# A change to a kernel

A Trainium2 kernel in raw Bass for eight cores. Each change is traced through the code before it is run; then its result is given, and at the end why.

## The inputs

From the reference program:

~~~python
D_MODEL = 1024
BATCH = 8
SEQ = 2048
DEPTH = 2
DEC_BATCH = 128
DEC_SEQ = 4
N_META = 16
D_MIX = D_MODEL
D_MLSTM = D_MIX // 2
D_LRU = D_MIX - D_MLSTM
MLSTM_HEADS = 4
MLSTM_HEAD_DIM = D_MLSTM // MLSTM_HEADS
LRU_BLOCKS = 8
LRU_BLOCK_DIM = D_LRU // LRU_BLOCKS
CONV_WIDTH = 4
LRU_C = 8.0
CHUNK = 64
D_FF = ((8 * D_MODEL // 3 + 127) // 128) * 128
EPS = 1e-6
SPLITS = [D_MLSTM, 2 * D_MLSTM, 3 * D_MLSTM, 4 * D_MLSTM, 4 * D_MLSTM + MLSTM_HEADS,
          4 * D_MLSTM + 2 * MLSTM_HEADS, 4 * D_MLSTM + 2 * MLSTM_HEADS + D_LRU]
D_IN = 4 * D_MLSTM + 2 * MLSTM_HEADS + 2 * D_LRU
def setup_inputs(seed: int = 0) -> dict:
    key = jax.random.key(seed)
    ks = jax.random.split(key, 40)
    f32 = jnp.float32
    def nrm(k, shape, scale):
        return jax.random.normal(k, shape, f32) * scale
    H, dh = MLSTM_HEADS, MLSTM_HEAD_DIM
    a_c = jax.random.uniform(ks[0], (DEPTH, D_LRU), f32, minval=0.9, maxval=0.999)
    s = a_c ** (1.0 / LRU_C)
    lru_lambda = jnp.log(s) - jnp.log1p(-s)
    b_gates = jnp.concatenate([nrm(ks[1], (DEPTH, H), 0.1),
                               3.0 + 3.0 * jax.random.uniform(ks[2], (DEPTH, H), f32)], axis=-1)
    return {
        'x_prompt': nrm(ks[3], (BATCH, SEQ, D_MODEL), 1.0),
        'x_sample': nrm(ks[4], (DEC_BATCH, DEC_SEQ, D_MODEL), 1.0),
        'state_mlstm_C': nrm(ks[5], (DEPTH, DEC_BATCH, H, dh, dh), 0.1),
        'state_mlstm_n': nrm(ks[6], (DEPTH, DEC_BATCH, H, dh), 0.5),
        'state_mlstm_m': nrm(ks[7], (DEPTH, DEC_BATCH, H), 1.0),
        'state_lru_h': nrm(ks[8], (DEPTH, DEC_BATCH, D_LRU), 0.5),
        'state_conv': nrm(ks[9], (DEPTH, DEC_BATCH, CONV_WIDTH - 1, D_LRU), 1.0),
        'meta_tokens': nrm(ks[10], (N_META, D_MODEL), 1.0),
        'g_ff1': 1.0 + nrm(ks[11], (DEPTH, D_MODEL), 0.02),
        'w_ff1_gate': nrm(ks[12], (DEPTH, D_MODEL, D_FF), D_MODEL ** -0.5),
        'w_ff1_up': nrm(ks[13], (DEPTH, D_MODEL, D_FF), D_MODEL ** -0.5),
        'w_ff1_down': nrm(ks[14], (DEPTH, D_FF, D_MODEL), D_FF ** -0.5),
        'g_mix': 1.0 + nrm(ks[15], (DEPTH, D_MODEL), 0.02),
        'w_in': nrm(ks[16], (DEPTH, D_MODEL, D_IN), D_MODEL ** -0.5),
        'b_gates': b_gates,
        'conv_w': nrm(ks[17], (DEPTH, CONV_WIDTH, D_LRU), CONV_WIDTH ** -0.5),
        'conv_b': nrm(ks[18], (DEPTH, D_LRU), 0.02),
        'w_rg_a': nrm(ks[19], (DEPTH, LRU_BLOCKS, LRU_BLOCK_DIM, LRU_BLOCK_DIM), LRU_BLOCK_DIM ** -0.5),
        'b_rg_a': nrm(ks[20], (DEPTH, D_LRU), 0.02),
        'w_rg_x': nrm(ks[21], (DEPTH, LRU_BLOCKS, LRU_BLOCK_DIM, LRU_BLOCK_DIM), LRU_BLOCK_DIM ** -0.5),
        'b_rg_x': nrm(ks[22], (DEPTH, D_LRU), 0.02),
        'lru_lambda': lru_lambda,
        'g_mlstm_out': 1.0 + nrm(ks[23], (DEPTH, D_MLSTM), 0.02),
        'g_lru_out': 1.0 + nrm(ks[24], (DEPTH, D_LRU), 0.02),
        'w_out': nrm(ks[25], (DEPTH, D_MIX, D_MODEL), D_MIX ** -0.5),
        'g_ff2': 1.0 + nrm(ks[26], (DEPTH, D_MODEL), 0.02),
        'w_ff2_gate': nrm(ks[27], (DEPTH, D_MODEL, D_FF), D_MODEL ** -0.5),
        'w_ff2_up': nrm(ks[28], (DEPTH, D_MODEL, D_FF), D_MODEL ** -0.5),
        'w_ff2_down': nrm(ks[29], (DEPTH, D_FF, D_MODEL), D_FF ** -0.5),
        'g_final': 1.0 + nrm(ks[30], (D_MODEL,), 0.02),
    }
~~~

## The kernel

This version passes the check below. Parts that the changes do not touch are left out, as marked.

~~~python
import math
import numpy as np
import concourse.bass as bass
import concourse.mybir as mybir
from concourse.bass_utils import run_bass_kernel_spmd
F32 = mybir.dt.float32
BF16 = mybir.dt.bfloat16
AF = mybir.ActivationFunctionType
ALU = mybir.AluOpType
AX = mybir.AxisListType.X
NCORES = 8
D = 1024
NKC = 8
SEQ = 2048
NMETA = 16
TP = NMETA + SEQ
# ... lines 17 to 19 left out
T = TP + NS
# ... lines 21 to 26 left out
DEPTH = 2
EPS = 1e-6
TILES = [(0, 512), (512, 512), (1024, 512), (1536, 512), (2048, 80)]
NTL = len(TILES)
CHUNKS = [(128 * c, 128) for c in range(16)] + [(2048, 16), (TP, NS)]
NCH = len(CHUNKS)
# ... lines 33 to 35 left out
NR8 = 5
# ... lines 37 to 56 left out
        self.done = sem
# ... lines 58 to 60 left out
    def tick(self, *label):
        self.n += 1
        if label:
            self.labels[label] = self.n
        return 1
    def note(self, *label):
        self.labels[label] = self.n
    def at(self, *label):
        return self.labels.get(label, 0)
    def wait_ge(self, sem, value):
        if value > self.passed.get(id(sem), 0):
            self.passed[id(sem)] = value
            self.e.wait_ge(sem, value)
class Slot:
    def __init__(self, sem):
        self.done = sem
        self.n = 0
    def tick(self):
        self.n += 1
        return 16
# ... lines 81 to 84 left out
def _emit(labels):
# ... lines 86 to 131 left out
    top = [nc.sbuf_base + (-nc.sbuf_base) % 64]
    def SB(nm, shp, dt=F32):
        n = 1
        for s in shp[1:]:
            n *= s
        n *= 2 if dt == BF16 else 4
        t = nc.alloc_sbuf_tensor_at(nm, list(shp), dt, offset=top[0])
        top[0] += n + (-n) % 32
        return t
    ps = [nc.alloc_psum_tensor(f"ps{i}", [128, 512], F32)[:] for i in range(4)]
    num = nc.alloc_psum_tensor("ps45", [128, 2, 512], F32)
    upd = nc.alloc_psum_tensor("ps67", [128, 2, 512], F32)
    ps += [num[:, 0, :], num[:, 1, :], upd[:, 0, :], upd[:, 1, :]]
    num4 = num[:, :, 0:258].rearrange("p g (h e) -> p g h e", e=129)
    upd4 = upd[:, :, 0:258].rearrange("p g (h e) -> p g h e", e=129)
    x = SB("x", [128, NKC, T])
    xn = SB("xn", [128, NKC, T], BF16)
# ... lines 149 to 155 stand in the diff
    tiny = SB("tiny", [128, 1])
    ones_f4 = SB("ones_f4", [H, 128])
    wg = SB("wg", [128, NKC, 36], BF16)
    rs = [SB("rs0", [128, 512]), SB("rs1", [128, 512])]
    wrg = SB("wrg", [128, 2, 4, 128], BF16)
    lruc = SB("lruc", [128, DEPTH, 16])
    stage0 = top[0]
# ... lines 163 to 168 left out
    top[0] = SBUF_END - 1024 - 1056 - 256
# ... lines 170 to 174 left out
    top[0] = stage0
    mixin = SB("m_mixin", [128, H, T], BF16)
    stage1 = top[0]
    top[0] = stage1
# ... lines 179 to 209 left out
    assert top[0] <= keep
    top[0] = qk_at[0]
    qd = [SB(f"s_qd{i}", [128, 16 * 65], BF16) for i in range(3)]
    qn = SB("s_qn", [128, H, 64], BF16)
    assert top[0] <= qk_at[1] - 2 * H * 80 * 2
    top[0] = rows_at
    qd.append(SB("s_qd3", [128, 16 * 65], BF16))
# ... lines 217 to 229 stand in the diff
    car = SB("l_car", [128, 4, 3])
    hcar = SB("l_hcar", [128, 4])
    php = SB("l_php", [128, 4])
    assert top[0] <= keep
# ... lines 234 to 240 left out
    def V(nm, l, j=0, n=1, rows=128):
        o = VOFF[(nm, l)] + j
        return vec[0:rows, o:o + n]
# ... lines 244 to 247 left out
    def w_lr(l, i):
        return l * 32 + 17 + i
    def w_s(l, i):
        return l * 32 + 15 + i
# ... lines 252 to 277 left out
    def lru_over(q, l):
        q.wait_ge(act.done, act.at("rsl", l, NTL - 1))
        q.wait_ge(dve.done, dve.at("yl", l, NTL - 1, 3))
# ... lines 281 to 300 left out
        c0, n = CHUNKS[c]
# ... lines 302 to 310 left out
    def turn(l, *use):
        if use not in turns[l]:
            turns[l].append(use)
        return ps[turns[l].index(use) % 8]
    def bank_freed(l, *use):
# ... lines 316 to 319 left out
        if kind == "px":
            return act.done, act.at("xes" if t == NTL - 1 else "xet", l, *turns[l][k][1:])
        if kind == "out":
            return dve.done, dve.at("xo", l, *turns[l][k][1:])
        if kind == "nmm":
# ... lines 325 to 337 stand in the diff
            pe.wait_ge(dve.done, dve.at("F+", key[0] - 1, 2 * NPC - 1))
        for kc in range(NKC):
            i = pe.e.matmul(pt[:, 0:n], lhsT=ones_b, rhs=xn[:, kc, c0:c0 + n], start=(kc == 0), stop=(kc == NKC - 1))
        i.then_inc(pe.done, pe.tick("nmm", key, ti))
    def before(l, f):
        return (l, 0) if f == 1 else (l - 1, 1)
# ... lines 344 to 350 stand in the diff
        return first + sum(20 * len(p) + 8 * NTL for p in GROUPS[:g])
    def ffn_freed(l, f, k):
# ... lines 353 to 361 left out
            return dve.done, dve.at("x+", l, f, g, k - 2 * U)
        if k % 2 == 1:
# ... lines 364 to 370 stand in the diff
            pe.wait_ge(dve.done, dve.at("xo", l, NTL - 1, NKC - 1))
        for g, pairs in enumerate(GROUPS):
# ... lines 373 to 375 left out
            for ti, (c0, n) in enumerate(TILES):
                for jl in range(nj):
                    jp, jj = pairs[jl // 2], jl % 2
# ... lines 379 to 383 left out
                    if g == 0 and jl == 0:
                        pe.wait_ge(dve.done, dve.at("xn", (l, f), ti))
# ... lines 386 to 423 left out
    def pe_gate_rows(l, t):
        c0, n = TILES[t]
# ... lines 426 to 428 left out
        pe.wait_ge(dve.done, dve.at("xn", (l, "mix"), t))
        for kc in range(NKC):
# ... lines 431 to 450 left out
        c0, n = TILES[t]
# ... lines 452 to 465 left out
        c0, n, t, lo, s = chunk(c)
# ... lines 467 to 475 left out
        c0, n, t, lo, s = chunk(c)
# ... lines 477 to 488 left out
        c0, n, t, lo, s = chunk(c)
# ... lines 490 to 495 left out
        c0, n, t, lo, s = chunk(c)
# ... lines 497 to 520 left out
        c0, n, t, lo, s = chunk(c)
# ... lines 522 to 531 left out
        c0, n, t, lo, s = chunk(c)
# ... lines 533 to 586 left out
    def pe_lru_in(l, t, cc):
        c0, n = TILES[t]
        wt = R8[w_lr(l, cc // 2) % NR8]
        o_ = (cc % 2) * 256
        px, py = turn(l, "px", t, cc), turn(l, "gelu", t, cc)
        pe.wait_ge(*r8_has(w_lr(l, cc // 2)))
        pe.wait_ge(*bank_freed(l, "px", t, cc))
        for kc in range(NKC):
            k = pe.e.matmul(px[:, 0:n], lhsT=wt[:, kc, o_:o_ + 128], rhs=xn[:, kc, c0:c0 + n], start=(kc == 0),
# ... lines 596 to 598 left out
        for kc in range(NKC):
            k = pe.e.matmul(py[:, 0:n], lhsT=wt[:, kc, o_ + 128:o_ + 256], rhs=xn[:, kc, c0:c0 + n], start=(kc == 0),
                            stop=(kc == NKC - 1))
        k.then_inc(pe.done, pe.tick("py", l, t, cc))
# ... lines 603 to 616 stand in the diff
        ph = turn(l, "rln", t)
        pe.wait_ge(*bank_freed(l, "rln", t))
        for cc in range(4):
            pe.wait_ge(act.done, act.at("sqh", l, t, cc))
            k = pe.e.matmul(ph[:, 0:n], lhsT=ones_b, rhs=xn[:, 4 + cc, c0:c0 + n], start=(cc == 0), stop=(cc == 3))
        k.then_inc(pe.done, pe.tick("hss", l, t))
    def pe_out(l, t, m):
        c0, n = TILES[t]
        wt = R8[w_out(l, m // 4) % NR8]
        pt = turn(l, "out", t, m)
        pe.wait_ge(*r8_has(w_out(l, m // 4)))
        pe.wait_ge(*bank_freed(l, "out", t, m))
        pe.wait_ge(dve.done, dve.at("yl", l, t, 3))
        for kc in range(NKC):
            k = pe.e.matmul(pt[:, 0:n], lhsT=wt[:, kc, (m % 4) * 128:(m % 4 + 1) * 128],
                            rhs=mixin[:, kc, c0:c0 + n] if kc < 4 else xn[:, kc - 4, c0:c0 + n], start=(kc == 0),
                            stop=(kc == NKC - 1))
        k.then_inc(pe.done, pe.tick("out", l, t, m))
        if t == NTL - 1 and m % 4 == 3:
# ... lines 636 to 659 stand in the diff
            pe_ffn(l, 0)
            pe_heads(l)
            pe_lru(l)
            pe_ffn(l, 1)
    def norm_before(key):
        l, f = key
        return (l, 0) if f == "mix" else ((l, "mix") if f == 1 else (l - 1, 1))
    def act_square(key, ti):
        c0, n = TILES[ti]
        if key[1] == 1:
            act.wait_ge(dve.done, dve.at("xo", key[0], ti, NKC - 1))
        elif key == (0, 0):
            act.wait_ge(d_x[ti].done, 16)
        else:
            l, f = (key[0], 0) if key[1] == "mix" else (key[0] - 1, 1)
            act.wait_ge(dve.done, dve.at("x+", l, f, LASTG, ti * NKC + NKC - 1))
        act.e.activation(out=xn[:, :, c0:c0 + n], in_=x[:, :, c0:c0 + n], func=AF.Square).then_inc(
            act.done, act.tick("sq", key, ti))
    def act_root(key, ti):
        c0, n = TILES[ti]
        b = ti % 2
        act.wait_ge(pe.done, pe.at("nmm", key, ti))
        if ti >= 2:
            act.wait_ge(dve.done, dve.at("xn", key, ti - 2))
        elif key != (0, 0):
            act.wait_ge(dve.done, dve.at("xn", norm_before(key), NTL - 1 - b))
        act.e.activation(out=rs[b][:, 0:n], in_=norm_bank(key, ti)[:, 0:n], func=AF.Ln, scale=1.0 / D,
                         bias=epsc[:, 0:1]).then_inc(act.done, act.tick("nln", key, ti))
        act.wait_ge(act.done, act.n)
# ... lines 689 to 695 stand in the diff
            nj = 2 * len(pairs)
            b0 = ffn_base(l, f, g)
            for ti, (c0, n) in enumerate(TILES):
                for jl in range(nj):
                    u = ti * nj + jl
                    if g == 0 and leads(l, f) and ti + 1 < NTL and jl == 0:
                        act_square((l, f), ti + 1)
# ... lines 703 to 711 left out
                    act.e.activation(out=sg[u % 2][:, 0:n], in_=ps[(b0 + 2 * u) % 7][:, 0:n], func=AF.Silu).then_inc(
# ... lines 713 to 715 left out
        for ti in range(NTL):
# ... lines 717 to 762 left out
    def act_q(l, t, h):
        n = TILES[t][1]
        act.wait_ge(pe.done, pe.at("pq", l, t, h))
        if t >= 2:
            act.wait_ge(pe.done, pe.at("num", l, 4 * t - 5))
# ... lines 768 to 800 left out
    def act_num_squares(l, c):
        n = chunk(c)[1]
        act.wait_ge(pe.done, pe.at("num", l, c))
# ... lines 804 to 808 left out
        c0, n, t, lo, s = chunk(c)
# ... lines 810 to 813 left out
    def act_heads(l):
        states_over(act, l)
        act.wait_ge(pe.done, pe.at("gmm", l, 0))
        act.e.mul(out=nbf[:], in_=V("b_f", l, rows=H), mul=-1.0).then_inc(act.done, act.tick())
# ... lines 818 to 851 left out
    def act_lru_copy(l, t, cc):
        c0, n = TILES[t]
        npr = min(n, TP - c0)
        px = turn(l, "px", t, cc)
        act.wait_ge(pe.done, pe.at("px", l, t, cc))
        if t > 0 or cc >= 2:
            back = (t, cc - 2) if cc >= 2 else (t - 1, cc + 2)
            act.wait_ge(dve.done, dve.at("xc", l, *back))
            act.wait_ge(pool.done, pool.at("car", l, *back))
        act.e.activation(out=xet[cc % 2][:, 3:3 + npr], in_=px[:, 0:npr], func=AF.Copy).then_inc(
            act.done, act.tick("xet", l, t, cc))
        if t == NTL - 1:
            act.e.activation(out=xes[:, cc, 3:7, :], in_=px[:, npr:n].rearrange("p (t b) -> p t b", b=NSQ),
                             func=AF.Copy).then_inc(act.done, act.tick("xes", l, t, cc))
    def act_lru_gelu(l, t, cc):
        n = TILES[t][1]
        py = turn(l, "gelu", t, cc)
        act.wait_ge(pe.done, pe.at("py", l, t, cc))
        if t > 0:
            act.wait_ge(dve.done, dve.at("hgl", l, t - 1, cc))
        act.e.activation(out=glb[:, cc, 0:n], in_=py[:, 0:n], func=AF.Gelu_apprx_tanh).then_inc(
            act.done, act.tick("gelu", l, t, cc))
    def act_lru_gates(l, t, cc):
        n = TILES[t][1]
# ... lines 876 to 882 stand in the diff
        act.e.activation(out=gi[:, cc, 0:n], in_=pi_[:, 0:n], func=AF.Tanh, bias=lruc[:, l, 12 + cc:13 + cc],
                         scale=0.5).then_inc(act.done, act.tick("ti", l, t, cc))
    def act_lru_decay(l, t, cc):
# ... lines 886 to 892 stand in the diff
        act.e.activation(out=gr[:, cc, 0:n], in_=gr[:, cc, 0:n], func=AF.Exp, bias=lruc[:, l, cc:cc + 1],
                         scale=lruc[:, l, cc:cc + 1]).then_inc(act.done, act.tick("a", l, t, cc))
        act.wait_ge(act.done, act.at("a2", l, t, cc))
        act.e.activation(out=w[:, 0:n], in_=w[:, 0:n], func=AF.Ln, scale=-1.0, bias=1.0).then_inc(
            act.done, act.tick("1-a2", l, t, cc))
        act.wait_ge(act.done, act.at("1-a2", l, t, cc))
        act.e.activation(out=w[:, 0:n], in_=w[:, 0:n], func=AF.Exp, scale=0.5, bias=lnh[:, 0:1]).then_inc(
            act.done, act.tick("root", l, t, cc))
    def act_lru_square(l, t, cc):
        c0, n = TILES[t]
        act.wait_ge(dve.done, dve.at("h", l, t, cc))
        act.wait_ge(pe.done, pe.at("py", l, t, 3))
        act.e.activation(out=xn[:, 4 + cc, c0:c0 + n], in_=gi[:, cc, 0:n], func=AF.Square).then_inc(
            act.done, act.tick("sqh", l, t, cc))
    def act_lru_root(l, t):
        n = TILES[t][1]
        act.wait_ge(pe.done, pe.at("hss", l, t))
        if t > 0:
            act.wait_ge(dve.done, dve.at("yl", l, t - 1, 3))
        act.e.activation(out=rsl[:, 0:n], in_=turn(l, "rln", t)[:, 0:n], func=AF.Ln, scale=1.0 / DLRU,
                         bias=epsc[:, 0:1]).then_inc(act.done, act.tick("rln", l, t))
        act.wait_ge(act.done, act.at("rln", l, t))
        act.e.activation(out=rsl[:, 0:n], in_=rsl[:, 0:n], func=AF.Exp, scale=-0.5).then_inc(
# ... lines 916 to 953 stand in the diff
        for l in range(DEPTH):
            sc = lruc[:, l, 4:8]
            act.e.activation(out=sc, in_=V("lru_lambda", l, 0, 4), func=AF.Exp, scale=-1.0).then_inc(act.done, act.tick())
# ... lines 957 to 962 left out
            act.e.mul(out=lruc[:, l, 8:12], in_=V("b_rg_a", l, 0, 4), mul=0.5).then_inc(act.done, act.tick())
            act.e.mul(out=lruc[:, l, 12:16], in_=V("b_rg_x", l, 0, 4), mul=0.5).then_inc(act.done, act.tick())
# ... lines 965 to 970 left out
    def dve_norm(key, ti, kc):
        c0, n = TILES[ti]
        l, f = key
        g = V("g_final", 0, kc) if f == "end" else V("g_mix" if f == "mix" else ("g_ff1" if f == 0 else "g_ff2"), l, kc)
        dve.wait_ge(act.done, act.at("rs", key, ti))
        dve.e.scalar_tensor_tensor(out=(x if f == "end" else xn)[:, kc, c0:c0 + n], in0=x[:, kc, c0:c0 + n], scalar=g,
# ... lines 977 to 983 stand in the diff
            nj = 2 * len(pairs)
            U = nj * NTL
            b0 = ffn_base(l, f, g)
            for ti, (c0, n) in enumerate(TILES):
                for jl in range(nj):
                    u = ti * nj + jl
# ... lines 990 to 995 left out
                    elif (l, f) != (0, 0):
                        dve.wait_ge(pe.done, pe.at("down", *before(l, f), LASTG, ti * NKC + NKC - 1))
                    dve.e.tensor_tensor(out=hg[:, jl, c0:c0 + n], in0=sg[u % 2][:, 0:n],
                                        in1=ps[(b0 + 2 * u + 1) % 7][:, 0:n], op=ALU.mult).then_inc(
                        dve.done, dve.tick("hg", l, f, g, u))
                    if f == 1 and g == 1 and u == 0:
# ... lines 1002 to 1009 stand in the diff
                    d = ti * NKC + m
                    dve.wait_ge(pe.done, pe.at("down", l, f, g, d))
                    if g > 0:
                        dve.wait_ge(dve.done, dve.at("x+", l, f, g - 1, d))
                    dve.e.scalar_tensor_tensor(out=x[:, m, c0:c0 + n], in0=ps[(b0 + 2 * U + d) % 7][:, 0:n], scalar=0.5,
                                               in1=x[:, m, c0:c0 + n], op0=ALU.mult, op1=ALU.add).then_inc(
# ... lines 1016 to 1019 left out
        for ti in (3, 4) if f == 1 else ():
            for kc in range(NKC):
                dve_norm(key_after(l, f), ti, kc)
    def dve_gate_sums(l, t):
        v = dve.e
        c0, n = TILES[t]
        npr = min(n, TP - c0)
# ... lines 1027 to 1031 left out
        v.tensor_tensor_scan(out=R3[:, 0:npr], data0=R2[0:H, 0:npr], data1=R2[0:H, 0:npr],
                             initial=0.0 if t == 0 else fcar[:, 0:1], op0=ALU.add, op1=ALU.max).then_inc(
            dve.done, dve.tick())
        if t == NTL - 1:
            v.tensor_copy(out=R3[:, npr:npr + NSQ], in_=R2[0:H, npr:npr + NSQ]).then_inc(dve.done, dve.tick())
            for st in range(1, NST):
                s0 = npr + NSQ * st
                dve.wait_ge(dve.done, dve.n)
                v.tensor_tensor(out=R3[:, s0:s0 + NSQ], in0=R3[:, s0 - NSQ:s0], in1=R2[0:H, s0:s0 + NSQ],
                                op=ALU.add).then_inc(dve.done, dve.tick())
        dve.wait_ge(dve.done, dve.n)
        v.tensor_copy(out=fcar[:], in_=R3[:, npr - 1:npr]).then_inc(dve.done, dve.tick())
        v.tensor_tensor(out=R1[:, 0:n], in0=R1[:, 0:n], in1=R3[:, 0:n], op=ALU.add).then_inc(dve.done, dve.tick())
# ... lines 1045 to 1047 left out
    def dve_gate_rows(l, t):
        v = dve.e
        c0, n = TILES[t]
        npr = min(n, TP - c0)
# ... lines 1052 to 1058 left out
        if t == NTL - 1:
            sv = lambda Rt: Rt[:, npr:n].rearrange("p (t b) -> p t b", b=NSQ)
            dve.wait_ge(d_m0.done, 16 * (l + 1))
            v.tensor_tensor(out=mnx[:], in0=R1[:, npr:npr + NSQ], in1=m0[:], op=ALU.max).then_inc(dve.done, dve.tick())
# ... lines 1063 to 1082 left out
    def dve_gate_decays(l, t):
# ... lines 1084 to 1087 left out
        dve.e.tensor_tensor(out=dce[:, :, 0:nd], in0=dcr[:, 0:nd].unsqueeze(1).to_broadcast([H, H, nd]),
                            in1=ident_f[0:H, 0:H].unsqueeze(2).to_broadcast([H, H, nd]), op=ALU.mult).then_inc(
# ... lines 1090 to 1098 left out
        c0, n, t, lo, s = chunk(c)
# ... lines 1100 to 1108 left out
        c0, n, t, lo, s = chunk(c)
# ... lines 1110 to 1127 left out
        c0, n, t, lo, s = chunk(c)
# ... lines 1129 to 1156 left out
    def dve_sample_q(l):
        v = dve.e
        c0, n, t, lo, s = chunk(NCH - 1)
# ... lines 1160 to 1166 left out
        for h in range(H):
            dve.wait_ge(act.done, act.at("q", l, t, h))
            qh = qT(t, h, lo, n)
            v.tensor_tensor(out=qd[h][:].rearrange("p (b u) -> p b u", u=65)[:, :, 0:64:16],
                            in0=qh.rearrange("p (t b) -> p b t", b=NSQ),
                            in1=dcs[:, h, :].unsqueeze(2).to_broadcast([128, NSQ, NST]), op=ALU.mult).then_inc(
                dve.done, dve.tick())
        dve.wait_ge(dve.done, dve.at("nT*", l))
        for h in range(H):
            v.tensor_tensor(out=qn[:, h, :].rearrange("p (t b) -> p t b", b=NSQ),
                            in0=qT(t, h, lo, n).rearrange("p (t b) -> p t b", b=NSQ),
                            in1=nT[:, h, :].unsqueeze(1).to_broadcast([128, NST, NSQ]), op=ALU.mult).then_inc(
                dve.done, dve.tick("qn", l))
    def dve_state_v(l, p):
# ... lines 1181 to 1183 left out
        dve.e.tensor_tensor(out=vwe[:], in0=vwx[0:NS, h, 0:128].unsqueeze(1).to_broadcast([NS, 8, 128]),
                            in1=ind_f[:, 8 * hf:8 * hf + 8].unsqueeze(2).to_broadcast([NS, 8, 128]),
                            op=ALU.mult).then_inc(dve.done, dve.tick("vwe", l, p))
    def dve_state(l, k):
# ... lines 1188 to 1192 left out
        v.tensor_tensor(out=F4, in0=F4, in1=dck[:, h, b0:b0 + 4].unsqueeze(2).to_broadcast([128, 4, 128]),
                        op=ALU.mult).then_inc(dve.done, dve.tick("F*", l, k))
        dve.wait_ge(dve.done, dve.at("F*", l, k))
        dve.wait_ge(pe.done, pe.at("uF", l, k))
        v.tensor_tensor(out=F4, in0=F4, in1=ps[7].rearrange("p (b e) -> p b e", e=128), op=ALU.add).then_inc(
# ... lines 1198 to 1200 left out
    def dve_heads(l):
# ... lines 1202 to 1207 left out
        for kc in range(NKC):
# ... lines 1209 to 1213 left out
        for kc in range(NKC):
# ... lines 1215 to 1238 left out
        v.tensor_tensor(out=nTo[:], in0=nT[:], in1=ps[3][:, 0:H * NSQ].rearrange("p (h b) -> p h b", b=NSQ),
                        op=ALU.add).then_inc(dve.done, dve.tick("nT", l))
        dve_columns(l, NCH - 1)
        dve_hmt(l, NCH - 1)
        stage_end(dve, l, "heads")
        dve.wait_ge(dve.done, dve.n)
    def dve_conv(l, t, cc):
# ... lines 1246 to 1259 stand in the diff
            dve.wait_ge(dve.done, dve.n)
            v.scalar_tensor_tensor(out=xo[:, 0:npr], in0=xe[:, 3 - k:3 - k + npr], scalar=cw(3 - k), in1=xo[:, 0:npr],
                                   op0=ALU.mult, op1=ALU.add).then_inc(dve.done, dve.tick("xc", l, t, cc))
        if t == NTL - 1:
            xcs = xo[:, npr:n].rearrange("p (t b) -> p t b", b=NSQ)
            dve.wait_ge(act.done, act.at("xes", l, t, cc))
            v.tensor_scalar(out=xcs, in0=xes[:, cc, 3:7, :], scalar1=cw(3), scalar2=V("conv_b", l, cc),
                            op0=ALU.mult, op1=ALU.add).then_inc(dve.done, dve.tick())
            for k in range(1, 4):
                dve.wait_ge(dve.done, dve.n)
                v.scalar_tensor_tensor(out=xcs, in0=xes[:, cc, 3 - k:7 - k, :], scalar=cw(3 - k), in1=xcs,
                                       op0=ALU.mult, op1=ALU.add).then_inc(dve.done, dve.tick("xc", l, t, cc))
    def dve_gated(l, t, cc):
# ... lines 1273 to 1290 stand in the diff
    def dve_sample_steps(l, t):
        npr = TP - TILES[t][0]
        dve.wait_ge(d_h0s.done, 16 * (l + 1))
        for st in range(NST):
            s0 = npr + NSQ * st
            prev = h0s[:] if st == 0 else gi[:, :, s0 - NSQ:s0]
            dve.wait_ge(dve.done, dve.n)
            dve.e.tensor_tensor(out=gr[:, :, s0:s0 + NSQ], in0=gr[:, :, s0:s0 + NSQ], in1=prev, op=ALU.mult).then_inc(
                dve.done, dve.tick())
            dve.wait_ge(dve.done, dve.n)
            dve.e.tensor_tensor(out=gi[:, :, s0:s0 + NSQ], in0=gi[:, :, s0:s0 + NSQ], in1=gr[:, :, s0:s0 + NSQ],
# ... lines 1302 to 1371 stand in the diff
        dve.wait_ge(d_vec.done, 16)
        v.tensor_copy(out=cb[:, 0:320], in_=cf[:, 0:320]).then_inc(dve.done, dve.tick())
# ... lines 1374 to 1385 left out
    def pool_r8(i, src, to=None):
        if i >= NR8:
            pool.wait_ge(pe.done, pe.at("used8", i - NR8))
        pool.e.dma_start(out=R8[i % NR8][:] if to is None else to, in_=src).then_inc(d_r8[i % NR8].done, d_r8[i % NR8].tick())
    asked = [0]
    def pool_items(last):
        for i in range(asked[0], min(last + 1, DEPTH * 32)):
            l, k = i // 32, i % 32
            if k < 11:
                pool_r8(i, wgu_d[l, 0, k])
            elif k < 15:
                pool_r8(i, win_d[l, k - 11])
            elif k < 17:
                pool_r8(i, sCT_d[l, 2 * (k - 15):2 * (k - 15) + 2].rearrange("h p b e -> p h b e"), states(i))
            elif k < 19:
                pool_r8(i, wlr_d[l, k - 17])
            elif k < 21:
                pool_r8(i, wout_d[l, k - 19])
            else:
                pool_r8(i, wgu_d[l, 1, k - 21])
        asked[0] = max(asked[0], last + 1)
    def pool_heads(l):
# ... lines 1408 to 1410 left out
        for c in range(NCH):
            c0, n, t, lo, s = chunk(c)
            if 12 <= c < 15:
                pool.wait_ge(pe.done, pe.at("num", l, 11))
# ... lines 1415 to 1425 left out
            if 0 < c < NCH - 1:
                pool.wait_ge(dve.done, dve.at("C", l, c - 1))
                p_.tensor_tensor(out=C[:], in0=C[:], in1=dcp[:, t % 2, :, s:s + 1].to_broadcast([128, H, 129]),
                                 op=ALU.mult).then_inc(pool.done, pool.tick("Cs", l, c))
                pool.wait_ge(pool.done, pool.at("Cs", l, c))
                pool.wait_ge(pe.done, pe.at("num", l, c - 1))
                p_.tensor_copy(out=Cb[:], in_=C[:]).then_inc(pool.done, pool.tick("Cb", l, c))
# ... lines 1433 to 1459 stand in the diff
        p.tensor_copy(out=hs_o[:], in_=gi[:, :, npr + 48:npr + 64]).then_inc(pool.done, pool.tick("lru", l))
    def pool_ffn(l, f):
        if f == 1:
            lru_over(pool, l)
        for g, pairs in enumerate(GROUPS):
# ... lines 1465 to 1473 left out
    def pool_program():
# ... lines 1475 to 1477 left out
        pool.e.dma_start(out=wrg[:], in_=wrg_d[0]).then_inc(d_wrg.done, d_wrg.tick())
        pool.e.dma_start(out=wg[:], in_=wgt_d[0]).then_inc(d_wg.done, d_wg.tick())
        for l in range(DEPTH):
# ... lines 1481 to 1483 left out
                pool.wait_ge(pe.done, pe.at("gmm", l, NTL - 1))
                pool.e.dma_start(out=wg[:], in_=wgt_d[l + 1]).then_inc(d_wg.done, d_wg.tick())
# ... lines 1486 to 1493 stand in the diff
            pool_ffn(l, 1)
    def sp_state_in(l, p):
# ... lines 1496 to 1511 left out
    def sp_heads(l):
# ... lines 1513 to 1520 left out
        sp.wait_ge(dve.done, dve.at("C", l, NCH - 2))
# ... lines 1522 to 1524 left out
    def sp_program():
        sp.e.dma_start(out=vec[:], in_=vec_d).then_inc(d_vec.done, d_vec.tick())
        sp.e.dma_start(out=cf[:], in_=cf_d).then_inc(d_cf.done, d_cf.tick())
        for ti, (c0, n) in enumerate(TILES):
# ... lines 1529 to 1531 left out
        for l in range(DEPTH):
# ... lines 1533 to 1536 left out
            sp.wait_ge(pool.done, pool.at("car", l, NTL - 1, 3))
            sp.e.dma_start(out=pcv_d[l], in_=car[:]).then_inc(d_pcv.done, d_pcv.tick())
# ... lines 1539 to 1544 left out
        for ti, (c0, n) in enumerate(TILES):
            sp.wait_ge(dve.done, dve.at("xn", (DEPTH, "end"), ti))
# ... lines 1547 to 1551 left out
        for ti in range(NTL):
# ... lines 1553 to 1570 left out
def _prep_shared(W):
# ... lines 1572 to 1590 left out
    for cc in range(4):
# ... lines 1592 to 1595 left out
    wrg = np.zeros((DEPTH, 128, 2, 4, 128), np.float32)
    for gi, nm in enumerate(("w_rg_a", "w_rg_x")):
# ... lines 1598 to 1676 left out
~~~

## The check

Each version is built for the chip and then run in the instruction-level simulator with its race detector on. The run must end, and the outputs must be finite and agree with the reference within bounds. A version can fail by a data race, a semaphore race, a deadlock, NaN or inf, wrong values, a read of memory that it has not written, or a refusal by the build. The simulator fills memory that was never written with NaN and refuses most reads of bytes that still belong to an earlier tile.

## Change 1, to the kernel above

~~~diff
--- before.py
+++ after.py
@@ -149,7 +149,11 @@
     vec = SB("vec", [128, NV])
     cf = SB("cf", [128, 512])
     cb = SB("cb", [128, 448], BF16)
-    R8 = [SB(f"r8_{i}", [128, NKC, 512], BF16) for i in range(NR8)]
+    r8_at = []
+    R8 = []
+    for i in range(NR8):
+        r8_at.append(top[0])
+        R8.append(SB(f"r8_{i}", [128, NKC, 512], BF16))
     epsc = SB("epsc", [128, 1])
     lnh = SB("lnh", [128, 1])
     lnk = SB("lnk", [128, 1])
@@ -217,13 +221,14 @@
     assert top[0] <= rows_at + 4096
     top[0] = stage1
     xet = [SB(f"l_xet{i}", [128, 3 + 512]) for i in range(2)]
-    xc = [SB(f"l_xc{i}", [128, 512]) for i in range(2)]
-    xcb = [SB(f"l_xcb{i}", [128, 512], BF16) for i in range(2)]
+    xc = [SB(f"l_xc{i}", [128, 512]) for i in range(4)]
     gr = SB("l_gr", [128, 4, 512])
     gi = SB("l_gi", [128, 4, 512])
     tmp = [SB(f"l_tmp{i}", [128, 512]) for i in range(2)]
     glb = SB("l_glb", [128, 4, 512], BF16)
-    rsl = SB("l_rsl", [128, 512])
+    rsl = rs[1]
+    hgl = [nc.alloc_sbuf_tensor_at(f"l_hgl{l}", [128, 4, 512], F32, offset=r8_at[(l * 32 + 16) % NR8])
+           for l in range(DEPTH)]
     xes = SB("l_xes", [128, 4, 7, NSQ])
     h0s = SB("l_h0s", [128, 4, NSQ])
     hs_o = SB("l_hso", [128, 4, NSQ])
@@ -325,13 +330,13 @@
             return act.done, act.at("nln", (l, 1), t)
         return act.done, act.at(kind, l, *turns[l][k][1:])
     def norm_bank(key, ti):
-        return turn(key[0], "nmm", ti) if key[1] == 1 and ti < 3 else ps[7]
+        return turn(key[0], "nmm", ti) if key[1] == 1 and ti == 0 else ps[7]
     def pe_norm(key, ti):
         c0, n = TILES[ti]
         pt = norm_bank(key, ti)
-        if key[1] == 1 and ti < 3:
+        if key[1] == 1 and ti == 0:
             pe.wait_ge(*bank_freed(key[0], "nmm", ti))
-        elif ti > 0 and (key[1] != 1 or ti > 3):
+        elif ti > (1 if key[1] == 1 else 0):
             pe.wait_ge(act.done, act.at("nln", key, ti - 1))
         pe.wait_ge(act.done, act.at("sq", key, ti))
         if ti == 0 and key[1] != 1 and key[0] >= 1:
@@ -344,7 +349,7 @@
     def key_after(l, f):
         return (l, "mix") if f == 0 else ((l + 1, 0) if l + 1 < DEPTH else (DEPTH, "end"))
     def leads(l, f):
-        return (l, f) == (0, 0)
+        return f == 1 or l == 0
     FFN_TURNS = sum(20 * len(p) + 8 * NTL for p in GROUPS)
     def ffn_base(l, f, g):
         first = FFN_TURNS if (l, f) == (1, 0) else 0
@@ -364,7 +369,7 @@
             return dve.done, dve.at("hg", l, f, g, k // 2)
         return act.done, act.at("sg", l, f, g, k // 2)
     def pe_ffn(l, f):
-        if leads(l, f):
+        if (l, f) == (0, 0):
             pe_norm((l, f), 0)
         if f == 1:
             lru_over(pe, l)
@@ -603,14 +608,14 @@
         if t == NTL - 1 and cc % 2 == 1:
             pe.note("used8", w_lr(l, cc // 2))
     def pe_lru_gates(l, t, cc):
-        n = TILES[t][1]
+        c0, n = TILES[t]
         pa, pi_ = turn(l, "tr", t, cc), turn(l, "ti", t, cc)
         pe.wait_ge(*bank_freed(l, "tr", t, cc))
         pe.wait_ge(pool.done, pool.at("xcb", l, t, cc))
-        pe.e.matmul(pa[:, 0:n], lhsT=wrg[:, 0, cc, :], rhs=xcb[cc % 2][:, 0:n], start=True, stop=True).then_inc(
+        pe.e.matmul(pa[:, 0:n], lhsT=wrg[:, 0, cc, :], rhs=xn[:, cc, c0:c0 + n], start=True, stop=True).then_inc(
             pe.done, pe.tick("pa", l, t, cc))
         pe.wait_ge(*bank_freed(l, "ti", t, cc))
-        pe.e.matmul(pi_[:, 0:n], lhsT=wrg[:, 1, cc, :], rhs=xcb[cc % 2][:, 0:n], start=True, stop=True).then_inc(
+        pe.e.matmul(pi_[:, 0:n], lhsT=wrg[:, 1, cc, :], rhs=xn[:, cc, c0:c0 + n], start=True, stop=True).then_inc(
             pe.done, pe.tick("pi", l, t, cc))
     def pe_lru_norm(l, t):
         c0, n = TILES[t]
@@ -636,24 +641,34 @@
             pe.note("used8", w_out(l, m // 4))
     def pe_lru(l):
         pe.wait_ge(d_wrg.done, 16 * (l + 1))
-        for t in range(NTL + 1):
+        for t in range(NTL):
             for cc in range(4):
-                if t < NTL:
-                    pe_lru_in(l, t, cc)
-                if t > 0 and cc == (1 if t < NTL else 0):
-                    pe_lru_norm(l, t - 1)
-                if t < NTL and cc > 0:
-                    pe_lru_gates(l, t, cc - 1)
+                pe_lru_in(l, t, cc)
+            if t > 1:
+                pe_out(l, t - 2, 0)
+                pe_out(l, t - 2, 1)
+            pe_lru_gates(l, t, 0)
+            if t > 1:
+                pe_out(l, t - 2, 2)
+            pe_lru_gates(l, t, 1)
+            if t > 1:
+                pe_out(l, t - 2, 3)
+            pe_lru_gates(l, t, 2)
+            pe_lru_gates(l, t, 3)
+            if t == NTL - 1:
+                pe_norm((l, 1), 0)
             if t > 0:
-                pe_out(l, t - 1, 0)
-                pe_out(l, t - 1, 1)
-            if t < NTL:
-                pe_lru_gates(l, t, 3)
-            if 2 <= t < NTL:
-                pe_norm((l, 1), t - 2)
-            if t > 0:
-                for m in range(2, NKC):
-                    pe_out(l, t - 1, m)
+                pe_lru_norm(l, t - 1)
+            if t > 1:
+                for m in range(4, NKC):
+                    pe_out(l, t - 2, m)
+        for m in range(4):
+            pe_out(l, NTL - 2, m)
+        pe_lru_norm(l, NTL - 1)
+        for m in range(4, NKC):
+            pe_out(l, NTL - 2, m)
+        for m in range(NKC):
+            pe_out(l, NTL - 1, m)
     def pe_program():
         pe.wait_ge(dve.done, dve.at("const"))
         for l in range(DEPTH):
@@ -689,7 +704,7 @@
         act.e.activation(out=rs[b][:, 0:n], in_=rs[b][:, 0:n], func=AF.Exp, scale=-0.5).then_inc(
             act.done, act.tick("rs", key, ti))
     def act_ffn(l, f):
-        if leads(l, f):
+        if (l, f) == (0, 0):
             act_square((l, f), 0)
             act_root((l, f), 0)
         for g, pairs in enumerate(GROUPS):
@@ -876,7 +891,9 @@
         pa, pi_ = turn(l, "tr", t, cc), turn(l, "ti", t, cc)
         act.wait_ge(pe.done, pe.at("pa", l, t, cc))
         if t > 0:
-            act.wait_ge(dve.done, dve.at("yl", l, t - 1, cc))
+            act.wait_ge(dve.done, dve.at("hgl", l, t - 1, cc))
+            act.wait_ge(dve.done, dve.at("hcar", l, t - 1))
+            act.wait_ge(act.done, act.at("sqh", l, t - 1, cc))
         act.e.activation(out=gr[:, cc, 0:n], in_=pa[:, 0:n], func=AF.Tanh, bias=lruc[:, l, 8 + cc:9 + cc],
                          scale=0.5).then_inc(act.done, act.tick("tr", l, t, cc))
         act.wait_ge(pe.done, pe.at("pi", l, t, cc))
@@ -886,7 +903,7 @@
         n = TILES[t][1]
         w = tmp[cc % 2]
         if t > 0 or cc >= 2:
-            act.wait_ge(dve.done, dve.at("gm", l, *((t, cc - 2) if cc >= 2 else (t - 1, cc + 2))))
+            act.wait_ge(pool.done, pool.at("gm", l, *((t, cc - 2) if cc >= 2 else (t - 1, cc + 2))))
         act.wait_ge(act.done, act.at("tr", l, t, cc))
         act.e.activation(out=w[:, 0:n], in_=gr[:, cc, 0:n], func=AF.Exp, bias=lruc[:, l, 4 + cc:5 + cc],
                          scale=lruc[:, l, 4 + cc:5 + cc]).then_inc(act.done, act.tick("a2", l, t, cc))
@@ -916,38 +933,39 @@
             act.done, act.tick("rsl", l, t))
     def act_lru(l):
         act.wait_ge(d_xes.done, 16 * (l + 1))
-        act_lru_copy(l, 0, 0)
-        act_lru_copy(l, 0, 1)
         for t in range(NTL):
+            if t > 0:
+                act_lru_decay(l, t - 1, 2)
+            act_lru_copy(l, t, 0)
+            if t > 0:
+                act_lru_decay(l, t - 1, 3)
+                act_lru_square(l, t - 1, 0)
+                act_lru_square(l, t - 1, 1)
+            act_lru_copy(l, t, 1)
             act_lru_gelu(l, t, 0)
             act_lru_gelu(l, t, 1)
             act_lru_copy(l, t, 2)
-            act_lru_gates(l, t, 0)
+            if t > 0:
+                act_lru_square(l, t - 1, 2)
+                act_lru_square(l, t - 1, 3)
             act_lru_gelu(l, t, 2)
             act_lru_copy(l, t, 3)
-            act_lru_gates(l, t, 1)
             act_lru_gelu(l, t, 3)
-            if t >= 2:
-                act_square((l, 1), t - 2)
-            act_lru_gates(l, t, 2)
-            act_lru_gates(l, t, 3)
             for cc in range(4):
-                act_lru_decay(l, t, cc)
-                if cc == 1 and t >= 2:
-                    act_root((l, 1), t - 2)
-                if cc >= 1 and t < NTL - 1:
-                    act_lru_square(l, t, cc - 1)
-            if t < NTL - 1:
-                act_lru_copy(l, t + 1, 0)
-                act_lru_square(l, t, 3)
-                act_lru_copy(l, t + 1, 1)
-            else:
-                for cc in range(4):
-                    act_lru_square(l, t, cc)
-            act_lru_root(l, t)
-        for t in (3, 4):
-            act_square((l, 1), t)
-            act_root((l, 1), t)
+                act_lru_gates(l, t, cc)
+            if t == NTL - 1:
+                act_root((l, 1), 0)
+            if t > 0:
+                act_lru_root(l, t - 1)
+            act_lru_decay(l, t, 0)
+            act_lru_decay(l, t, 1)
+            if t == NTL - 2:
+                act_square((l, 1), 0)
+        act_lru_decay(l, NTL - 1, 2)
+        act_lru_decay(l, NTL - 1, 3)
+        for cc in range(4):
+            act_lru_square(l, NTL - 1, cc)
+        act_lru_root(l, NTL - 1)
     def act_program():
         act.wait_ge(d_vec.done, 16)
         act.wait_ge(dve.done, dve.at("const"))
@@ -977,7 +995,7 @@
                                    in1=rs[ti % 2][:, 0:n], op0=ALU.mult, op1=ALU.mult).then_inc(
             dve.done, dve.tick("xn", key, ti))
     def dve_ffn(l, f):
-        if leads(l, f):
+        if (l, f) == (0, 0):
             for kc in range(NKC):
                 dve_norm((l, f), 0, kc)
         for g, pairs in enumerate(GROUPS):
@@ -1002,8 +1020,8 @@
                         dve_state_v(l, 0)
                     if state_half(f, g, ti, jl) is not None:
                         dve_state(l, state_half(f, g, ti, jl))
-                    if g == 0 and leads(l, f) and ti + 1 < NTL and jl >= 2:
-                        for kc in range(2 * (jl - 2), 2 * (jl - 1)):
+                    if g == 0 and leads(l, f) and ti + 1 < NTL and jl in (2, 3, 4):
+                        for kc in range(3 * (jl - 2), min(3 * (jl - 1), NKC)):
                             dve_norm((l, f), ti + 1, kc)
             for ti, (c0, n) in enumerate(TILES):
                 for m in range(NKC):
@@ -1246,14 +1264,13 @@
         v = dve.e
         c0, n = TILES[t]
         npr = min(n, TP - c0)
-        xe, xo = xet[cc % 2], xc[cc % 2]
+        xe, xo = xet[cc % 2], xc[cc]
         cw = lambda j: V("conv_w", l, j * 4 + cc)
         dve.wait_ge(pool.done, pool.at("halo", l, t, cc))
         dve.wait_ge(act.done, act.at("xet", l, t, cc))
-        if t > 0 or cc >= 2:
-            back = (t, cc - 2) if cc >= 2 else (t - 1, cc + 2)
-            dve.wait_ge(pool.done, pool.at("xcb", l, *back))
-            dve.wait_ge(dve.done, dve.at("gx", l, *back))
+        if t > 0:
+            dve.wait_ge(pool.done, pool.at("xcb", l, t - 1, cc))
+            dve.wait_ge(dve.done, dve.at("gx", l, t - 1, cc))
         v.tensor_scalar(out=xo[:, 0:npr], in0=xe[:, 3:3 + npr], scalar1=cw(3), scalar2=V("conv_b", l, cc),
                         op0=ALU.mult, op1=ALU.add).then_inc(dve.done, dve.tick())
         for k in range(1, 4):
@@ -1273,18 +1290,15 @@
         n = TILES[t][1]
         dve.wait_ge(act.done, act.at("ti", l, t, cc))
         dve.wait_ge(dve.done, dve.at("xc", l, t, cc))
-        dve.e.scalar_tensor_tensor(out=gi[:, cc, 0:n], in0=gi[:, cc, 0:n], scalar=1.0, in1=xc[cc % 2][:, 0:n], op0=ALU.add,
+        dve.e.scalar_tensor_tensor(out=gi[:, cc, 0:n], in0=gi[:, cc, 0:n], scalar=1.0, in1=xc[cc][:, 0:n], op0=ALU.add,
                                    op1=ALU.mult).then_inc(dve.done, dve.tick("gx", l, t, cc))
     def dve_scan(l, t, cc):
         c0, n = TILES[t]
         npr = min(n, TP - c0)
-        dve.wait_ge(act.done, act.at("root", l, t, cc))
-        dve.wait_ge(dve.done, dve.at("gx", l, t, cc))
-        dve.e.tensor_tensor(out=gi[:, cc, 0:n], in0=gi[:, cc, 0:n], in1=tmp[cc % 2][:, 0:n], op=ALU.mult).then_inc(
-            dve.done, dve.tick("gm", l, t, cc))
         if t > 0:
             dve.wait_ge(dve.done, dve.at("hcar", l, t - 1))
-        dve.wait_ge(dve.done, dve.at("gm", l, t, cc))
+        dve.wait_ge(act.done, act.at("a", l, t, cc))
+        dve.wait_ge(pool.done, pool.at("gm", l, t, cc))
         dve.e.tensor_tensor_scan(out=gi[:, cc, 0:npr], data0=gr[:, cc, 0:npr], data1=gi[:, cc, 0:npr],
                                  initial=0.0 if t == 0 else hcar[:, cc:cc + 1], op0=ALU.mult, op1=ALU.add).then_inc(
             dve.done, dve.tick("h", l, t, cc))
@@ -1302,70 +1316,87 @@
                                 op=ALU.add).then_inc(dve.done, dve.tick())
         for cc in range(4):
             dve.note("h", l, t, cc)
+    def hgl_at(l, t):
+        return hgl[l] if t < NTL - 1 else gr
     def dve_gate_out(l, t, cc):
         n = TILES[t][1]
         dve.wait_ge(act.done, act.at("gelu", l, t, cc))
         dve.wait_ge(dve.done, dve.at("h", l, t, cc))
-        dve.e.scalar_tensor_tensor(out=gr[:, cc, 0:n], in0=gi[:, cc, 0:n], scalar=V("g_lru_out", l, cc),
+        if t == 0:
+            dve.wait_ge(pe.done, pe.at("num", l, NCH - 1))
+        else:
+            dve.wait_ge(dve.done, dve.at("yl", l, t - 1, cc))
+        dve.e.scalar_tensor_tensor(out=hgl_at(l, t)[:, cc, 0:n], in0=gi[:, cc, 0:n], scalar=V("g_lru_out", l, cc),
                                    in1=glb[:, cc, 0:n], op0=ALU.mult, op1=ALU.mult).then_inc(
             dve.done, dve.tick("hgl", l, t, cc))
     def dve_yl(l, t, cc):
         c0, n = TILES[t]
         dve.wait_ge(act.done, act.at("rsl", l, t))
         dve.wait_ge(dve.done, dve.at("hgl", l, t, cc))
-        dve.e.tensor_tensor(out=xn[:, cc, c0:c0 + n], in0=gr[:, cc, 0:n], in1=rsl[:, 0:n], op=ALU.mult).then_inc(
+        dve.e.tensor_tensor(out=xn[:, cc, c0:c0 + n], in0=hgl_at(l, t)[:, cc, 0:n], in1=rsl[:, 0:n], op=ALU.mult).then_inc(
             dve.done, dve.tick("yl", l, t, cc))
     def dve_out(l, t, m):
         c0, n = TILES[t]
         dve.wait_ge(pe.done, pe.at("out", l, t, m))
         dve.e.tensor_tensor(out=x[:, m, c0:c0 + n], in0=turn(l, "out", t, m)[:, 0:n], in1=x[:, m, c0:c0 + n],
                             op=ALU.add).then_inc(dve.done, dve.tick("xo", l, t, m))
+    def dve_carry(l, t):
+        dve.wait_ge(dve.done, dve.at("h", l, t, 3))
+        dve.e.tensor_copy(out=hcar[:], in_=gi[:, :, TILES[t][1] - 1]).then_inc(dve.done, dve.tick("hcar", l, t))
     def dve_lru(l):
         for t in range(NTL):
+            if t > 0:
+                dve_scan(l, t - 1, 2)
             dve_conv(l, t, 0)
             if t > 0:
-                dve_yl(l, t - 1, 0)
-                dve_yl(l, t - 1, 1)
+                dve_scan(l, t - 1, 3)
+                dve_gate_out(l, t - 1, 2)
+                dve_carry(l, t - 1)
             dve_conv(l, t, 1)
             if t > 0:
-                dve_yl(l, t - 1, 2)
-                dve_yl(l, t - 1, 3)
+                dve_gate_out(l, t - 1, 3)
+            dve_conv(l, t, 2)
+            dve_conv(l, t, 3)
+            if t > 1:
+                for m in range(3):
+                    dve_out(l, t - 2, m)
             dve_gated(l, t, 0)
-            dve_conv(l, t, 2)
             dve_gated(l, t, 1)
-            dve_conv(l, t, 3)
+            if t > 1:
+                dve_out(l, t - 2, 3)
             dve_gated(l, t, 2)
+            dve_gated(l, t, 3)
+            if t > 1:
+                dve_out(l, t - 2, 4)
+                dve_out(l, t - 2, 5)
             if t > 0:
-                dve_out(l, t - 1, 0)
-                dve_out(l, t - 1, 1)
-            dve_gated(l, t, 3)
-            for cc in range(4):
-                dve_scan(l, t, cc)
-                if t > 0:
-                    dve_out(l, t - 1, 2 + cc)
-                if t < NTL - 1:
-                    dve_gate_out(l, t, cc)
-            if t == NTL - 1:
-                dve_sample_steps(l, t)
                 for cc in range(4):
-                    dve_gate_out(l, t, cc)
-            else:
-                dve.wait_ge(dve.done, dve.at("h", l, t, 3))
-                dve.e.tensor_copy(out=hcar[:], in_=gi[:, :, TILES[t][1] - 1]).then_inc(dve.done, dve.tick("hcar", l, t))
-            if t > 0:
-                dve_out(l, t - 1, 6)
-                dve_out(l, t - 1, 7)
-            if t >= 2:
-                for kc in range(NKC):
-                    dve_norm((l, 1), t - 2, kc)
+                    dve_yl(l, t - 1, cc)
+            dve_scan(l, t, 0)
+            if t > 1:
+                dve_out(l, t - 2, 6)
+                dve_out(l, t - 2, 7)
+            if t < NTL - 1:
+                dve_gate_out(l, t, 0)
+            dve_scan(l, t, 1)
+            if t < NTL - 1:
+                dve_gate_out(l, t, 1)
+        dve_scan(l, NTL - 1, 2)
+        dve_scan(l, NTL - 1, 3)
+        dve_sample_steps(l, NTL - 1)
+        for cc in range(4):
+            dve_gate_out(l, NTL - 1, cc)
+        for kc in range(NKC):
+            dve_norm((l, 1), 0, kc)
+            if kc % 2 == 1:
+                dve_out(l, NTL - 2, kc // 2)
         for cc in range(4):
             dve_yl(l, NTL - 1, cc)
+        for m in range(4, NKC):
+            dve_out(l, NTL - 2, m)
         for m in range(NKC):
             dve_out(l, NTL - 1, m)
         dve.wait_ge(dve.done, dve.n)
-        for t in (3, 4):
-            for kc in range(NKC):
-                dve_norm((l, 1), t, kc)
     def dve_program():
         v = dve.e
         dve.wait_ge(d_cf.done, 16)
@@ -1433,27 +1464,52 @@
             pool.wait_ge(act.done, act.at("sig", l, c))
             p_.tensor_tensor(out=sig[c % 2][0:n, :], in0=sig[c % 2][0:n, :], in1=gml[0:n, :], op=ALU.mult).then_inc(
                 pool.done, pool.tick("sg", l, c))
+    def pool_halo(l, t, cc):
+        p = pool.e
+        c0, n = TILES[t]
+        npr = min(n, TP - c0)
+        back = (t, cc - 2) if cc >= 2 else (t - 1, cc + 2)
+        if back[0] >= 0:
+            pool.wait_ge(dve.done, dve.at("xc", l, *back))
+        pool.wait_ge(pool.done, pool.at("car", l, t - 1, cc) if t > 0 else pool.at("car0", l))
+        p.tensor_copy(out=xet[cc % 2][:, 0:3], in_=car[:, cc, :]).then_inc(pool.done, pool.tick("halo", l, t, cc))
+        pool.wait_ge(act.done, act.at("xet", l, t, cc))
+        pool.wait_ge(pool.done, pool.at("halo", l, t, cc))
+        p.tensor_copy(out=car[:, cc, :], in_=xet[cc % 2][:, npr:npr + 3]).then_inc(
+            pool.done, pool.tick("car", l, t, cc))
+    def pool_gate_in(l, t, cc):
+        c0, n = TILES[t]
+        pool.wait_ge(dve.done, dve.at("xc", l, t, cc))
+        pool.wait_ge(pe.done, pe.at("py", l, t, 3))
+        pool.e.tensor_copy(out=xn[:, cc, c0:c0 + n], in_=xc[cc][:, 0:n]).then_inc(
+            pool.done, pool.tick("xcb", l, t, cc))
+    def pool_gated(l, t, cc):
+        n = TILES[t][1]
+        pool.wait_ge(act.done, act.at("root", l, t, cc))
+        pool.wait_ge(dve.done, dve.at("gx", l, t, cc))
+        pool.e.tensor_tensor(out=gi[:, cc, 0:n], in0=gi[:, cc, 0:n], in1=tmp[cc % 2][:, 0:n], op=ALU.mult).then_inc(
+            pool.done, pool.tick("gm", l, t, cc))
     def pool_lru(l):
         p = pool.e
         p.memset(car[:], 0.0).then_inc(pool.done, pool.tick("car0", l))
-        for t, (c0, n) in enumerate(TILES):
-            npr = min(n, TP - c0)
+        for t in range(NTL):
+            if t > 0:
+                pool_gated(l, t - 1, 2)
+            pool_halo(l, t, 0)
+            if t > 0:
+                pool_gated(l, t - 1, 3)
+            pool_halo(l, t, 1)
+            pool_halo(l, t, 2)
+            pool_halo(l, t, 3)
             for cc in range(4):
-                back = (t, cc - 2) if cc >= 2 else (t - 1, cc + 2)
-                if back[0] >= 0:
-                    pool.wait_ge(dve.done, dve.at("xc", l, *back))
-                pool.wait_ge(pool.done, pool.at("car", l, t - 1, cc) if t > 0 else pool.at("car0", l))
-                p.tensor_copy(out=xet[cc % 2][:, 0:3], in_=car[:, cc, :]).then_inc(
-                    pool.done, pool.tick("halo", l, t, cc))
-                pool.wait_ge(act.done, act.at("xet", l, t, cc))
-                pool.wait_ge(pool.done, pool.at("halo", l, t, cc))
-                p.tensor_copy(out=car[:, cc, :], in_=xet[cc % 2][:, npr:npr + 3]).then_inc(
-                    pool.done, pool.tick("car", l, t, cc))
-                pool.wait_ge(dve.done, dve.at("xc", l, t, cc))
-                if back[0] >= 0:
-                    pool.wait_ge(pe.done, pe.at("pi", l, *back))
-                p.tensor_copy(out=xcb[cc % 2][:, 0:n], in_=xc[cc % 2][:, 0:n]).then_inc(
-                    pool.done, pool.tick("xcb", l, t, cc))
+                pool_gate_in(l, t, cc)
+            pool_gated(l, t, 0)
+            pool_gated(l, t, 1)
+        pool.wait_ge(dve.done, dve.at("yl", l, NTL - 2, 3))
+        pool_items(w_s(l, 1) + NR8)
+        pool_items(w_lr(l, 1) + NR8)
+        pool_gated(l, NTL - 1, 2)
+        pool_gated(l, NTL - 1, 3)
         npr = TP - TILES[NTL - 1][0]
         pool.wait_ge(dve.done, dve.at("h", l, NTL - 1, 3))
         p.tensor_copy(out=php[:], in_=gi[:, :, npr - 1]).then_inc(pool.done, pool.tick())
@@ -1486,8 +1542,6 @@
             pool_items(w_s(l, 0) + NR8)
             stage_end(pool, l, "heads")
             pool_lru(l)
-            pool_items(w_s(l, 1) + NR8)
-            pool_items(w_lr(l, 1) + NR8)
             if l + 1 < DEPTH:
                 pool.e.dma_start(out=wrg[:], in_=wrg_d[l + 1]).then_inc(d_wrg.done, d_wrg.tick())
             pool_items(w_out(l, 1) + NR8)
~~~

### Trace

1. Inventory, in the diff's order.
   - `r8_at` records each R8 offset. `xc` goes from 2 to 4 buffers, `xcb` is removed, `rsl = rs[1]`, and `hgl[l]` overlays R8 slot `(l*32+16) % 5`.
   - `norm_bank`/`pe_norm`: for f == 1 only ti 0 takes a turn bank; ti 1 to 4 use `ps[7]`.
   - `leads` now holds for f == 1; the ti 0 prologues stay with (0,0).
   - Gate matmuls read `xn[:, cc]`. New orders on PE, ACT, DVE and Pool; "gm" moves to Pool; gate outputs go to `hgl`; `pool_items` moves into `pool_lru`.

2. Space. Removed: two `xcb` at 1024 B and `rsl` at 2048 B, 4096 B in all. Added: two `xc` at 2048 B, 4096 B. The net is zero, so the later addresses stand. `hgl` is 4*512*4 = 8192 B and an R8 slot is 8*512*2 = 8192 B, an exact fit.

3. Who else owns the `hgl` slot? For l = 0 it is slot 1 (item 16, `w_s(0,1)`); for l = 1 it is slot 3 (item 48). The next tenants are items 21 and 53.
   - Before the heads end, `pool_items(w_s(l, 0) + NR8)` asks only up to 20 or 52, so neither is loaded early.
   - The first write, `dve_gate_out` at t = 0, waits `pe.at("num", l, NCH - 1)`, the sample chunk, where the states serve as a matmul operand. The body of that matmul is left out.
   - Item 21 is asked for after `pool.wait_ge(dve.done, dve.at("yl", l, NTL - 2, 3))`, which follows the last `hgl` read. Tile 4 uses `gr`.
   - Between tiles, `gate_out(t, cc)` waits `yl(t-1, cc)`. For cc 0 and 1 that ran earlier in trip t. For cc 2 and 3 of tile t, issued in trip t+1, it ran in trip t. No self-wait points forward.

4. `xn[:, cc]` as gate input. Pool writes it after `pe.at("py", l, t, 3)`. The Trainium skill's TensorE page says matmuls complete in program order, so all px/py reads of that tile are over. `yl(t)` overwrites it after `rsl(t)`, hence after `hss(t)`, which PE issues behind gates(t). The bf16 operand and its shape match `xcb`.

5. `rsl = rs[1]`.
   - Earlier readers are mix norms 1 and 3. `pe_gate_rows` waited "xn" for every mix tile before PE could reach `hss`, which `act_lru_root` waits on.
   - During the LRU only norm ti 0 runs, on `rs[0]`.
   - Afterwards `act_root((l,1), 1)` names only "xn" of (l,"mix") tile 3. Can it overwrite `rs[1]` before `yl(4, 3)` has read it? It first waits on nmm, which PE issues in the FFN behind `lru_over(pe, l)`; that waits `dve.at("yl", l, NTL - 1, 3)`. The order is carried through PE.

6. `gi`, `gr`, `tmp`, `xc`, `hcar`.
   - Gates(t) overwrite `gi` and `gr` after `hgl(t-1, cc)`, `hcar(t-1)` and `sqh(t-1, cc)`. `hcar` follows `h(t-1, 3)`, so the scans of `gr` are done; `yl` no longer reads `gr` for tiles 0 to 3.
   - Pool's "gm" waits root and gx. The scan waits "a" explicitly plus "gm". `decay` reuses `tmp` after Pool "gm" of the earlier user.
   - `conv(t)` waits `xcb(t-1, cc)` and `gx(t-1, cc)` for its own buffer. That covers the removed two-buffer waits.
   - At tile 4 the sample steps follow all four scans, and `note("h")` makes squares, `php` and gate_out wait for them. The Pool multiply has SBUF operands only, which is legal.

7. Turn numbers, in PE order. t0: 0–15. t1: 16–31, with rln0 at 32. t2: inputs 33–40, out 41, 42, tr/ti 43, 44, out 45, 46, 47, out 48, 49–52, rln1 53, out 54–57. Tile 3 begins at 58, tile 4 at 83. There nmm is 103, rln3 104, out(2,4..7) 105–108, out(3,0..3) 109–112, rln4 113, out(3,4..7) 114–117, out(4,·) 118–125. Turn k waits for k-8.

8. Deadlock, middle trip t = 2.
   - gelu 3 (40) waits rln0, which ACT issues in trip 1 after gates, and `hss(0)` is already issued. tr2 (49) waits xo(0,0); DVE gives that after conv 3 and before `gated(2,0)`.
   - DVE then needs out(0,2), PE turn 45, which waits px(2,2) (37). `copy(2,2)` waits `xc(2,0)`, which DVE gives early.
   - ACT `decay(1,2)` waits `gm(1,0)`, issued at the end of Pool's trip 1. Pool `halo(2,0)` waits `xet(2,0)`, right behind that decay. `gm(1,3)` follows `decay(1,3)`, then `scan(1,3)`, then squares 2 and 3. The order closes without a cycle.

9. Last trips.
   - `act_square((l,1),0)` waits xo(0,7), produced in trip 2. nmm (103) waits turn 95, xo(2,2), which DVE issues before `gated(4,0)`.
   - Pool stops at `yl(3,3)`; that needs `rsl(3)`, behind `act_root((l,1),0)` and `hss(3)`, none of which need `gm(4,2)`. Items 22 and 23 need px/py of tile 4 only.
   - In the tail DVE does scans, sample steps and gate_outs, then out(3,0..3), which PE issues before `hss(4)`. rln4 (113) waits xo(2,4), already done. out(3,7) (117) waits xo(3,0), done before `yl(4)`. 118 waits xo(3,1); 121 waits rln4. No cycle.

10. `ps[7]` for norm (l,1) ti = 1, which waits on no earlier nln. Turn 119, out(4,1), used that bank. `pe_ffn` holds `pe.wait_ge(dve.done, dve.at("xo", l, NTL - 1, NKC - 1))` ahead of the group loop; its guard is not printed but it sits beside the f == 1 `lru_over`. FFN banks are mod 7, so never bank 7.
    - Does the state update, which reads `ps[7]`, meet these norms? Its operand `dve_state_v(l, 0)` first comes at g == 1, and PE's g == 0 pass waits "xn" for tile 4, thus past the last nln.

11. FFN norms. The old `jl >= 2` rule, two kc per jl, covered eight kc with nj = 6; the new jl 2, 3, 4 give 0–2, 3–5, 6–7. `act_square` on tile ti+1 waits xo of that tile, so out's reads of `xn` are over. The printed DVE and ACT conditions call `leads`; PE's trigger line is left out. (1,0) stays a non-leader, served by `key_after(0,1)`.

12. Weighing. No printed line leaves an access unordered or a wait unsatisfied. The riskiest new access is `hgl` in a borrowed weight slot: the num wait closes its entry and the `yl(l, NTL-2, 3)` wait closes its exit. What remains is left-out text: the PE norm trigger in the FFN, and the frees of the first eight turns. The forecast is a pass.

Verdict before the run: it passes the check (chance of passing: 78 in 100).

### Result

The version passed the check. It also gave the right result on a Trainium2 chip.

## Why change 1 passed

A near version deadlocked:

~~~text
DeadlockException: Deadlock detected!
simulate(): machine quiescent with 5 timeline(s) still parked — deadlock:
  Core 0: PE waits for ACT, ACT waits for PE.
  Core 0: PE is stuck at I-6286 (EventSemaphore, just before kernel.py:636): act_done (Sem101) is 531 and must be >= 536. ACT I-19197 (Activation, kernel.py:897) would add 1, but comes 2 instructions after I-19195, where ACT is stuck; 837 more instructions would add to it.
[cut]
~~~

From that version to this one:

~~~diff
--- before.py
+++ after.py
@@ -645,6 +645,4 @@
             for cc in range(4):
                 pe_lru_in(l, t, cc)
-            if t == NTL - 1:
-                pe_norm((l, 1), 0)
             if t > 1:
                 pe_out(l, t - 2, 0)
@@ -658,4 +656,6 @@
             pe_lru_gates(l, t, 2)
             pe_lru_gates(l, t, 3)
+            if t == NTL - 1:
+                pe_norm((l, 1), 0)
             if t > 0:
                 pe_lru_norm(l, t - 1)
~~~

The easiest place to break is where PE issues `pe_norm((l, 1), 0)` in trip t = 4, because its result occupies a turn bank. The rule comes from the code: turn k uses `ps[k % 8]`, and a bank that held "nmm" is free only at `act.at("nln", (l, 1), t)`. ACT issues `act_root((l, 1), 0)` after all four `act_lru_gates`.

In the near version the norm stood right after the four `pe_lru_in` calls, as turn 91. Turn 99, out(2, 3), then needs its nln. PE issues out(2, 3) before `pe_lru_gates(l, t, 2)`, while ACT must pass gate 2 before the root.

The message's counts fit. ACT is parked two instructions before a `kernel.py:897` activation, the tanh "tr". From 531, tr2, ti2, tr3 and ti3 give 535, and nln gives 536, the value PE wants before a `pe_out` matmul. The message does not name cc, but the distance of five increments to nln makes it 2.

In the passing version the norm follows `pe_lru_gates(l, t, 3)` as turn 103. Its bank returns at turn 111, out(3, 2), when every gate has been issued, so ACT can reach the root.

The trace in hindsight. Steps 7 to 9 decided it: the turn list with nmm at 103 behind gates 99–102, and the trip-by-trip search for a cycle. One remark in the trace is false: step 10 says that the guard of the "xo" wait is not printed. The diff prints `if f == 1:` and `lru_over(pe, l)` as lines 369 and 370, and the wait is line 371 at the same indent, so that guard covers it; the conclusion of the step stands. Step 9 checked what turn 103 itself waits for (95), but not the later user, turn 111, out(3, 2), which waits for nln; a wait of that kind, at turn 99, killed the near version.

The result settles the doubts left open in step 12 for this run: the PE norm trigger in the FFN and the frees of the first eight turns, both in left-out lines. Step 3's states reader and step 11's nj = 6 also rested on left-out lines.

To carry over. When a matmul that takes a bank from a rotating list of eight banks is moved in PE order, find the turn eight later and check that the engine freeing the bank can get there without work that PE issues after that turn.
